# A change to a kernel

A Trainium2 kernel in Tile for eight cores. Each change is traced through the code before it is run; then its result is given, and at the end why.

## The inputs

From the reference program:

~~~python
D_MODEL = 1024
BATCH = 1
SEQ = 256
DEPTH = 2
D_MIX = D_MODEL
RG_WIDTH = D_MIX // 2
RG_BLOCKS = 8
RG_BLOCK = RG_WIDTH // RG_BLOCKS
CONV_W = 4
RG_C = 8.0
A_MIN = 0.9
A_MAX = 0.999
NSA_WIDTH = D_MIX - RG_WIDTH
HEAD_DIM = 64
N_HEADS = NSA_WIDTH // HEAD_DIM
N_KV = 2
HPG = N_HEADS // N_KV
KV_WIDTH = N_KV * HEAD_DIM
ROPE_DIM = HEAD_DIM // 4
ROPE_THETA = 500000.0
CMP_LEN = 32
CMP_STRIDE = 16
CMP_HIDDEN = 2 * HEAD_DIM
SEL_LEN = 64
SEL_TOPN = 16
WINDOW = 512
N_BRANCH = 3
Q_BLOCK = 128
EPS = 1e-6
NEG = -1e30
BIG = 1e30
N_IN = 2 * RG_WIDTH + 2 * NSA_WIDTH + 6 * KV_WIDTH + N_BRANCH * N_HEADS
kernel_name = "hybrid_rglru_nsa_parallel_heads"
_drawn_inputs = setup_float32
def setup_float32(seed: int = 0) -> dict:
    key = jax.random.key(0)
    ks = jax.random.split(key, 20)
    f32 = jnp.float32
    n = jax.random.normal
    a0 = jax.random.uniform(ks[10], (DEPTH, RG_WIDTH), f32, A_MIN, A_MAX)
    s0 = a0 ** (1.0 / RG_C)
    return {
        "x": n(ks[0], (BATCH, SEQ, D_MODEL), f32),
        "norm_g": 1.0 + 0.02 * n(ks[1], (DEPTH, D_MODEL), f32),
        "w_in": n(ks[2], (DEPTH, D_MODEL, N_IN), f32) * D_MODEL ** -0.5,
        "conv_w": n(ks[3], (DEPTH, CONV_W, RG_WIDTH), f32) * CONV_W ** -0.5,
        "conv_b": 0.01 * n(ks[4], (DEPTH, RG_WIDTH), f32),
        "rg_wr": n(ks[5], (DEPTH, RG_BLOCKS, RG_BLOCK, RG_BLOCK), f32) * RG_BLOCK ** -0.5,
        "rg_br": 0.01 * n(ks[6], (DEPTH, RG_WIDTH), f32),
        "rg_wi": n(ks[7], (DEPTH, RG_BLOCKS, RG_BLOCK, RG_BLOCK), f32) * RG_BLOCK ** -0.5,
        "rg_bi": 0.01 * n(ks[8], (DEPTH, RG_WIDTH), f32),
        "rg_lambda": jnp.log(s0) - jnp.log1p(-s0),
        "q_norm_g": 1.0 + 0.02 * n(ks[9], (DEPTH, HEAD_DIM), f32),
        "k_norm_g": 1.0 + 0.02 * n(ks[11], (DEPTH, N_BRANCH, HEAD_DIM), f32),
        "cmp_pe_k": 0.02 * n(ks[12], (DEPTH, CMP_LEN, HEAD_DIM), f32),
        "cmp_w1_k": n(ks[13], (DEPTH, CMP_LEN * HEAD_DIM, CMP_HIDDEN), f32) * (CMP_LEN * HEAD_DIM) ** -0.5,
        "cmp_w2_k": n(ks[14], (DEPTH, CMP_HIDDEN, HEAD_DIM), f32) * CMP_HIDDEN ** -0.5,
        "cmp_pe_v": 0.02 * n(ks[15], (DEPTH, CMP_LEN, HEAD_DIM), f32),
        "cmp_w1_v": n(ks[16], (DEPTH, CMP_LEN * HEAD_DIM, CMP_HIDDEN), f32) * (CMP_LEN * HEAD_DIM) ** -0.5,
        "cmp_w2_v": n(ks[17], (DEPTH, CMP_HIDDEN, HEAD_DIM), f32) * CMP_HIDDEN ** -0.5,
        "w_out": n(ks[18], (DEPTH, D_MIX, D_MODEL), f32) * D_MIX ** -0.5,
    }
def setup_float32(seed=0):
    import zlib
    import numpy as np
    out = dict(_drawn_inputs(seed))
    spreads = {}
    factors = {'norm_g': 5.013,
     'rg_br': 8.0,
     'rg_bi': 8.0,
     'q_norm_g': 8.0,
     'k_norm_g': 8.0,
     'cmp_pe_k': 8.0,
     'cmp_pe_v': 8.0,
     'conv_b': 2.727}
    for name, (base, spread) in spreads.items():
        noise = np.random.default_rng([zlib.crc32(name.encode()), seed]).standard_normal(out[name].shape)
        drawn = base * np.exp(spread * noise) if base else spread * noise
        out[name] = __import__('jax').numpy.asarray(drawn.astype(out[name].dtype))
    for name, factor in factors.items():
        out[name] = (out[name] * factor).astype(out[name].dtype)
    return out
def setup_inputs():
    return {k: jnp.asarray(v).astype(jnp.bfloat16) for k, v in setup_float32(0).items()}
~~~

## The kernel

This version passes the check below. Parts that the changes do not touch are left out, as marked.

~~~python
import numpy as np
import ml_dtypes
import concourse.bass as bass
from concourse import mybir
BF = mybir.dt.bfloat16
F32 = mybir.dt.float32
F32R = mybir.dt.float32r
AF = mybir.ActivationFunctionType
ALU = mybir.AluOpType
AX = mybir.AxisListType
G8 = [list(range(8))]
EPS = 1e-6
CLAMP = -43.0
def input_shard_spec():
    return {}
def _tables():
    pos = np.arange(256, dtype=np.float64)
    inv = 500000.0 ** (-np.arange(8, dtype=np.float64) / 8)
    ch = np.arange(128) % 64
    def cs(p):
        c = np.ones((128, len(p)))
        s = np.zeros((128, len(p)))
        for i in range(128):
            if ch[i] < 16:
                a = p * inv[ch[i] % 8]
                c[i], s[i] = np.cos(a), np.sin(a)
        return c, s
    C, S = cs(pos)
    Cc, Sc = cs(np.arange(16) * 16.0 + 31.0)
    f = np.concatenate([C, Cc, S, Sc], axis=1)[:16].astype(np.float32)
    rot = np.zeros((128, 128))
    for m in range(128):
        if ch[m] < 8:
            rot[m + 8, m] = -1.0
        elif ch[m] < 16:
            rot[m - 8, m] = 1.0
    ident = np.eye(128)
    mask = np.where(np.arange(128)[None, :] <= np.arange(128)[:, None], 0.0, -1e30)
    t = np.arange(256)
    ce = np.arange(16) * 16 + 31
    cm = np.where(((ce[None, :] <= t[:, None]) | (t[:, None] < 31)) & (np.arange(16)[None, :] < 15), 0.0, -1e30)
    b = np.concatenate([ident, rot, mask, mask.T, cm[:128], cm[128:],
                        (t >= 31).astype(float).reshape(2, 128).T], axis=1).astype(ml_dtypes.bfloat16)
    return f, b, cm.T.astype(ml_dtypes.bfloat16)
def kernel(tc, ins, outs):
# ... lines 46 to 50 left out
    c_dr = nc.inline_tensor(c_np, name="tabc")
    sp, po, ve, sc, pe = nc.sync, nc.gpsimd, nc.vector, nc.scalar, nc.tensor
    pid = nc.partition_id()
    grp = pid // 4
    qtr = pid % 4
    from contextlib import ExitStack
    with ExitStack() as st:
        P = st.enter_context(tc.sbuf_pool(name="sb", bufs=1))
        PP = st.enter_context(tc.psum_pool(name="ps", bufs=7))
        PW = st.enter_context(tc.psum_pool(name="pw", bufs=1))
        cnt = [0]
        def sb(shape, dt, name):
            cnt[0] += 1
            return P.tile(shape, dt, name=f"{name}_{cnt[0]}")
        def ps(shape, name, dt=F32):
            cnt[0] += 1
            return PP.tile(shape, dt, name=f"{name}_{cnt[0]}", tag="ps")
        act = sc.activation
        sc.preload_act_table_set("natural_log_exp_and_others")
        def wsrc(l, lo, n):
            return ins["w_in"][l, :, bass.ds(lo, n)].rearrange("(k p) n -> p k n", p=128)
        dma = sp.dma_start
        def pair(l, name, lo, step):
            w = sb([128, 8, 128], BF, name)
            for a in range(2):
                LD.append(dma(out=w[:, :, a * 64:(a + 1) * 64], in_=wsrc(l, lo + a * step, 64)))
            return w
        LD = []
        x_nat = sb([128, 2, 1024], BF, "xnat")
        tb = sb([128, 546], BF, "tb")
        cmT_b = sb([16, 256], BF, "cmT")
        rowsg = sb([16, 128], BF, "rowsg")
        rowsa = sb([6, 128], BF, "rowsa")
        rows2 = sb([96, 128], BF, "rows2")
        lamr = sb([16, 64], BF, "lamr")
        cs_t = sb([128, 544], F32, "cs")
        pe_rows = sb([64, 128], BF, "perows")
        xown = sb([128, 2, 128], BF, "xown")
        wr_b = sb([64, 2, 2, 64], BF, "wrb")
        W = [dict(), dict()]
        for l in range(2):
            W[l]["w1"] = sb([128, 32, 64], BF, "w1bd")
            W[l]["w2"] = sb([64, 4, 128], BF, "w2")
        xsrc = ins["x"][0].rearrange("(t p) d -> p t d", p=128)
        dma(out=x_nat[:, :, 0:512], in_=xsrc[:, :, 0:512])
        dma(out=tb[:, 0:128], in_=b_dr[:, 0:128])
        dma(out=rowsg[:], in_=ins["norm_g"].rearrange("l (k p) -> (l k) p", p=128))
        dma(out=x_nat[:, :, 512:1024], in_=xsrc[:, :, 512:1024])
        po.memset(rows2[:], 0.0)
        po.memset(cs_t[:, 0:272], 1.0)
        po.memset(cs_t[:, 272:544], 0.0)
        po.dma_start(out=rows2[0:64, 0:64], in_=ins["conv_w"].rearrange("l k (b c) -> (l k b) c", c=64))
        for r0, a, n in [(64, 0, "conv_b"), (80, 0, "rg_bi"), (80, 1, "rg_br")]:
            po.dma_start(out=rows2[r0:r0 + 16, a * 64:a * 64 + 64], in_=ins[n].rearrange("l (b c) -> (l b) c", c=64))
        po.dma_start(out=lamr[:], in_=ins["rg_lambda"].rearrange("l (b c) -> (l b) c", c=64))
        wz = sb([128, 256], BF, "wz")
        ve.memset(wz[:], 0.0)
# ... lines 108 to 118 left out
        chls = [sb([128, 3 - l, 256], BF, "ch") for l in range(2)]
        kc_t = sb([128, 16], F32R, "kct")
        Z0 = sb([128, 256], F32, "Z0")
        O1 = sb([128, 128], F32, "O1")
        ve.memset(Z0[:], 0.0)
# ... lines 124 to 131 left out
        for b in range(2):
            ve.tensor_copy(qz[b][hv[1 - b]], Z0[hv[1 - b]])
        ve.tensor_copy(vv[:, :, :, 64:66], O1[:, 0:8].rearrange("p (a b c) -> p a b c", a=2, b=2))
        ve.tensor_copy(vc[:, 64:66], O1[0:16, 0:2])
        ve.memset(rowsa[:], 0.0)
        ve.memset(W[0]["w1"][0:64, :, 32:64], 0.0)
        ve.memset(W[0]["w1"][64:128, :, 0:32], 0.0)
        po.memset(W[0]["w2"][:], 0.0)
        for l in range(2):
            po.memset(chls[l][:, 2 - l], 0.0)
        def load_w1(l):
            for a, n in enumerate(["cmp_w1_k", "cmp_w1_v"]):
                LD.append(dma(out=W[l]["w1"][a * 64:(a + 1) * 64, :, a * 32:(a + 1) * 32],
                              in_=ins[n][l, :, bass.ds(qtr * 32, 32)].rearrange("(j c) h -> c j h", c=64)))
        def load_w2(l):
            LD.append(dma(out=W[l]["w2"][0:32, :, 0:64], in_=ins["cmp_w2_k"][l].rearrange("(r p) c -> p r c", p=32)))
            LD.append(dma(out=W[l]["w2"][32:64, :, 64:128], in_=ins["cmp_w2_v"][l].rearrange("(r p) c -> p r c", p=32)))
        def load_gn(l):
            wg = sb([128, 8, 128], BF, "wg")
            for a, lo in enumerate((pid * 64 + 512, pid * 64 + 2304)):
                LD.append(dma(out=wg[:, :, a * 64:(a + 1) * 64], in_=wsrc(l, lo, 64)))
            W[l]["g"] = wg
            wn = sb([128, 8, 132], BF, "wn")
            for a in range(2):
                LD.append(dma(out=wn[:, :, a * 64:(a + 1) * 64], in_=wsrc(l, grp * 64 + 1920 + 256 * a, 64)))
            LD.append(dma(out=wn[:, :, 128:131], in_=wsrc(l, pid * 3 + 2816, 3)))
            W[l]["n"] = wn
        def load_o(l):
            src = ins["w_out"][l, :, bass.ds(pid * 128, 128)]
            wa = sb([64, 8, 128], BF, "wa")
            LD.append(dma(out=wa[:], in_=src[0:512].rearrange("(r p) n -> p r n", p=64)))
            wb = sb([128, 4, 128], BF, "wb")
            for a in range(4):
                LD.append(dma(out=wb[:, a], in_=src[512:1024].rearrange("(r a p) n -> a r p n", a=4, p=16)[a]))
            W[l]["o"] = (wa, wb)
        W[0]["kc"] = pair(0, "wkc", grp * 64 + 1536, 128)
        dma(out=pe_rows[:, 0:64], in_=ins["cmp_pe_k"].rearrange("l j c -> (l j) c"))
        dma(out=pe_rows[:, 64:128], in_=ins["cmp_pe_v"].rearrange("l j c -> (l j) c"))
        W[0]["xq"] = pair(0, "wxq", pid * 64, 1024)
        for a in range(2):
            dma(out=cs_t[a * 64:a * 64 + 16], in_=f_dr[:, :])
        dma(out=tb[:, 128:546], in_=b_dr[:, 128:546])
        dma(out=rowsa[0:2, 64:128], in_=ins["q_norm_g"][:, :])
        dma(out=rowsa[2:4], in_=ins["k_norm_g"][:, 1:3].rearrange("l a c -> l (a c)"))
        dma(out=rowsa[4:6, 0:64], in_=ins["k_norm_g"][:, 0])
        load_w1(0)
        W[0]["k"] = pair(0, "wk", grp * 64 + 1792, 256)
        load_gn(0)
        load_w2(0)
        dma(out=cmT_b[:], in_=c_dr[:, :])
        load_o(0)
        dma(out=xown[:], in_=ins["x"][0, :, bass.ds(pid * 128, 128)].rearrange("(t p) d -> p t d", p=128))
        for a, n in enumerate(["rg_wi", "rg_wr"]):
            po.dma_start(out=wr_b[:, :, a], in_=ins[n][:, bass.ds(pid, 1)].rearrange("l o c d -> c (l o) d"))
        def hold(lds, inst, why):
            for i in lds:
                tc.add_manual_dep(i.ins, inst.ins.name, mybir.DependencyInfo(mybir.DependencyClass.Sync, mybir.DependencyReason.DATA), reason=why)
        with tc.manual_schedule(engines={mybir.EngineType.PE, mybir.EngineType.Activation, mybir.EngineType.DVE}):
            C, Cc, S, Sc = cs_t[:, 0:256], cs_t[:, 256:272], cs_t[:, 272:528], cs_t[:, 528:544]
            ident_b, mask_b, maskT_b, cm_b = tb[:, 0:128], tb[:, 256:384], tb[:, 384:512], tb[:, 512:544]
            ve.tensor_copy(id_r, ident_b)
            def mm(o, a, b, first=False, last=False):
                return pe.matmul(o, a, b, start=first, stop=last, skip_group_check=True)
            pw = PW.tile([128, 256], F32, name="pw")
            def warm(n):
                for _ in range(n):
                    mm(pw[:], wz[:, 0:128], wz[:], True, True)
# ... lines 199 to 205 left out
            def square(a, t, v):
                xx = x_nat[:, t, a * 512:(a + 1) * 512]
                if v:
                    ve.tensor_tensor_reduce(junk2[:], xx, xx, 1.0, 0.0, ALU.mult, ALU.add, ssh[:, a, t:t + 1])
                else:
                    act(junk[:], xx, AF.Square, accum_out=ssh[:, a, t:t + 1])
            colg = sb([128, 16], F32, "colg")
            ve.tensor_copy(colg[:], rp[:])
            square(0, 0, False)
            square(0, 1, True)
            xh = sb([128, 8, 256], BF, "xh")
            xl = sb([128, 8, 256], BF, "xl")
            for k in range(8):
# ... lines 219 to 223 left out
                g = colg[:, k:k + 1]
                act(xh[:, k], xp[:], AF.Copy, scale=g)
                ve.scalar_tensor_tensor(xl[:, k], xp[:], g, xh[:, k], op0=ALU.mult, op1=ALU.subtract)
            square(1, 0, False)
            square(1, 1, False)
            cola = sb([128, 6], F32, "cola")
            cols = sb([128, 12], F32, "cols")
            sp8, sp16 = sb([128, 2], F32, "sp8"), sb([128, 2], F32, "sp16")
            gown = sb([128, 1], F32, "gown")
            lam, nab, lw, sp1 = lamr[:], sb([16, 64], F32, "nab"), sb([16, 128], F32R, "lw"), sb([16, 64], F32, "sp1")
            X = {}
            def lamA():
                ve.tensor_copy(lw[:, 0:64], Z0[0:16, 0:64])
                ve.tensor_scalar(sp1[:], lam, -1.0, 0.0, op0=ALU.mult, op1=ALU.max)
                ve.scalar_tensor_tensor(nab[:], lam, -1.0, lam, op0=ALU.mult, op1=ALU.min)
            def lamB():
                act(nab[:], nab[:], AF.Exp)
                act(nab[:], nab[:], AF.Ln, bias=1.0)
            def lamC():
                ve.tensor_tensor(lw[:, 64:128], sp1[:], nab[:], op=ALU.add)
            def trC():
                X["l"] = ps([128, 16], "setl")
                mm(X["l"][:], lw[:], id_r[0:16, 0:16], True, True)
            def lamD():
                for d, s in ((sp8, -8.0), (sp16, -16.0)):
                    ve.tensor_scalar(d[64:128], X["l"][64:128].rearrange("p (l b) -> p l b", b=8)[:, :, bass.ds(pid, 1)].rearrange("p l b -> p (l b)"), s, None, op0=ALU.mult)
            def trA():
                X["a"] = ps([128, 160], "seta", BF)
                pe.transpose(X["a"][:, 0:64], pe_rows[:], ident_b[0:64, 0:64])
                pe.transpose(X["a"][:, 64:160], rows2[:], ident_b[0:96, 0:96])
            def cpA():
                for l in range(2):
                    ve.tensor_copy(chls[l][:, 2 - l, 0:32], X["a"][:, 32 * l:32 * l + 32])
                ve.tensor_copy(cols[:], X["a"][:, 64:160].rearrange("p (a b) -> p a b", b=8)[:, :, bass.ds(pid, 1)].rearrange("p a b -> p (a b)"))
                ve.tensor_copy(gown[:], colg[:, bass.ds(pid + 8, 1)])
            def trB():
                X["b"] = ps([128, 6], "setb", BF)
                pe.transpose(X["b"][:], rowsa[:], ident_b[0:6, 0:6])
            def cpB():
                ve.tensor_copy(cola[:], X["b"][:])
            ir = tb[:, 0:256].rearrange("p (a n) -> p a n", a=2)
            def rope_consts(l, cola, e):
                T = {}
                gq = sb([128, 1], F32, "gq")
                T["k"] = sb([128, 2, 128], F32R, "kIR")
                T["q"] = sb([128, 2, 128], F32R, "qIR")
                e.tensor_scalar(T["k"][:], ir, cola[:, 2 + l:3 + l], None, op0=ALU.mult)
                e.tensor_scalar(gq[:], cola[:, l:l + 1], 0.125, None, op0=ALU.mult)
                e.tensor_scalar(T["q"][:].rearrange("p a (b n) -> p a b n", b=2), ir[:, :, 64:128].unsqueeze(2).broadcast_to([128, 2, 2, 64]),
                                gq[:], None, op0=ALU.mult)
                return T
            def cmp_consts(l, cola, T, e):
                T["c"] = sb([64, 2, 64], F32R, "cIR")
                e.tensor_scalar(T["c"][:], ir[0:64, :, 0:64], cola[0:64, 4 + l:5 + l], None, op0=ALU.mult)
            def rg_consts(l, cols, T, e):
                T["cd"] = sb([64, 4, 64], F32R, "cd")
                e.tensor_tensor(T["cd"][:], ident_b[0:64, 0:64].unsqueeze(1).broadcast_to([64, 4, 64]),
                                cols[0:64, 4 * l:4 * l + 4].unsqueeze(2).broadcast_to([64, 4, 64]), op=ALU.mult)
                T["wr"] = sb([64, 2, 64], F32R, "wrr")
                po.tensor_copy(T["wr"][:], wr_b[:, l])
            def gather(name, dst, src, pat="R p f -> S p R f", sizes=None):
                with tc.collective(replica_groups=G8, shared_outs=[dst], sems=1, stream=name) as cc:
                    (rs,) = cc.sems
                    inc = cc.remote_dma_broadcast_einops(dst, src, remote_sem=rs, repeat=pat, sizes=sizes)
                    cc.wait_inc(rs, inc, acquire=[dst])
            class L:
                pass
            def layer(l, xs, ssq, T):
                D = W[l]
# ... lines 293 to 295 left out
                def op(f):
                    ops[f.__name__] = f
                    return f
                def tile(name, shape, dt=F32):
                    t = sb(shape, dt, name)
                    setattr(o, name, t)
                    return t
                def ptile(name, shape):
                    t = ps(shape, name)
                    setattr(o, name, t)
                    return t
                def proj(pt, w, lo=0, hi=None, nx=len(xs)):
                    tot = 8 * nx
                    hi = tot if hi is None else hi
                    i0 = None
                    for n in range(lo, hi):
                        i = mm(pt, w[:, n % 8], xs[n // 8][:, n % 8], n == 0, n == tot - 1)
                        i0 = i0 or i
                    return i0
                ln_, rn, te = tile("ln", [128, 2]), tile("rn", [128, 2], F32R), tile("te", [128, 2], F32R)
                rnf = rn[:].bitcast(F32)
                @op
                def stats():
                    act(ln_[:], ssq[:], AF.Ln, scale=1.0 / 1024, bias=epsb[:])
                    act(rn[:], ln_[:], AF.Exp, scale=-0.5)
                @op
                def te_():
                    ve.tensor_scalar(te[:], ssq[:], EPS / 1024, EPS * EPS, op0=ALU.mult, op1=ALU.add)
                @op
                def pc():
                    ptile("pc", [128, 256])
                    o.first = proj(o.pc[:], D["kc"])
                @op
                def rb():
                    ptile("rb", [128, 256])
                    for t in range(2):
                        mm(o.rb[:, t * 128:(t + 1) * 128], rn[:, t:t + 1].broadcast_to([128, 128]), id_r, t == 0, True)
                @op
                def rstd():
                    act(tile("rstd", [128, 256])[:], o.rb[:], AF.Copy)
                chl = chls[l]
                ch, cl = chl[:, 0], chl[:, 1]
                @op
                def c32():
                    ve.tensor_tensor(tile("c32", [128, 256])[:], o.pc[:], o.rstd[:], op=ALU.mult)
                @op
                def chi():
                    if two:
                        act(ch, o.c32[:], AF.Copy)
                    else:
                        ve.tensor_tensor(ch, o.pc[:], o.rstd[:], op=ALU.mult)
                @op
                def clo():
                    ve.tensor_tensor(cl, o.c32[:], ch, op=ALU.subtract)
                @op
                def pk():
                    proj(ptile("pk", [128, 256])[:], D["k"])
                @op
                def px():
                    proj(ptile("px", [128, 256])[:], D["xq"])
                @op
                def pxa():
                    proj(ptile("px", [128, 256])[:], D["xq"], 0, 4 * len(xs))
                @op
                def pxb():
                    proj(o.px[:], D["xq"], 4 * len(xs))
                def head(i, n):
                    z = "pk" if i == 0 else "px"
                    sq, t1, t2, rk = (tile(m + n, [128, 256], d) for m, d in (("sq", F32R), ("t1", F32R), ("t2", F32R), ("rk", F32)))
                    def f_sq():
                        act(sq[:], getattr(o, z)[:], AF.Square)
                    def f_t1():
                        ve.tensor_tensor(t1[:], getattr(o, z)[:], C, op=ALU.mult)
                    def f_t2():
                        ve.tensor_tensor(t2[:], getattr(o, z)[:], S, op=ALU.mult)
                    def f_pm():
                        pm = ptile("pm" + n, [128, 256])
                        mm(pm[:], (blk_r, blkq_r)[i], sq[:], True)
                        for t in range(2):
                            mm(pm[:, t * 128:(t + 1) * 128], te[:, t:t + 1].broadcast_to([128, 128]), id_r, False, True)
                    def f_pr():
                        pr = ptile("pr" + n, [128, 256])
                        for a, tt in enumerate((t1, t2)):
                            mm(pr[:], T[n][:, a], tt[:], a == 0, a == 1)
                    def f_ln():
                        act(rk[:], getattr(o, "pm" + n)[:], AF.Ln)
                    def f_ex():
                        act(rk[:], rk[:], AF.Exp, scale=-0.5)
# ... lines 384 to 387 left out
                kht = tile("kh", [128, 256], F32R)
                @op
                def kh():
                    ve.tensor_tensor(kht[:], o.prk[:], rkk[:], op=ALU.mult)
                @op
                def qz0():
                    ve.tensor_tensor(qz[0][hv[0]], o.prq[hv[0]], rkq[hv[0]], op=ALU.mult)
                @op
                def qz1():
                    ve.tensor_tensor(qz[1][hv[1]], o.prq[hv[1]], rkq[hv[1]], op=ALU.mult)
                @op
                def H():
                    ns = len(xs) + 1
                    ph = ptile("ph", [64, ns, 16])
                    s4 = chl[:].rearrange("p s (n j) -> p s n j", j=16)
                    for j in range(32):
                        if j < 16:
                            mm(ph[:], D["w1"][:, j], s4[:, :, 0:16, j], j == 0, False)
                        else:
                            mm(ph[:, :, 0:15], D["w1"][:, j], s4[:, :, 1:16, j - 16], False, j == 31)
                hct, hg, hpt = tile("hc", [64, 16]), tile("hg", [64, 16]), tile("hp", [64, 16], F32R)
# ... lines 409 to 411 left out
                @op
                def hc():
                    ve.tensor_copy(cst[:], o.ph[:, len(xs), 0:1])
                    if two:
                        ve.tensor_reduce(hz[:], o.ph[:, 0:2].rearrange("p s n -> p n s"), op=ALU.add, axis=AX.X)
                        o.hz_ = hz[:]
                    else:
                        o.hz_ = o.ph[:, 0]
                    ve.tensor_scalar(hct[:], o.hz_, cst[:], CLAMP, op0=ALU.add, op1=ALU.max)
                def sig(nm, out_, in_, shape):
                    e = tile("e" + nm, shape)
                    ops[nm + "1"] = lambda: act(e[:], in_, AF.Exp, scale=-1.0)
                    ops[nm + "2"] = lambda: act(e[:], e[:], AF.Ln, bias=1.0)
                    ops[nm + "3"] = lambda: act(out_, e[:], AF.Exp, scale=-1.0)
                sig("h", hg[:], hct[:], [64, 16])
                @op
                def hpay():
                    ve.scalar_tensor_tensor(hpt[:], o.hz_, cst[:], hg[:], op0=ALU.add, op1=ALU.mult)
                    gather(f"h{l}", hall[:], hpt[:])
                w2r = tile("w2r", [64, 4, 128], F32R)
                @op
                def w2c():
                    po.tensor_copy(w2r[:], D["w2"][:])
                @op
                def hsel():
                    o.hs_i = ve.tensor_copy(hst[:], hall[:, bass.ds(grp * 4, 4)])
                @op
                def kcv():
                    pkc, pvc = ptile("pkc", [64, 16]), ptile("pvc", [16, 64])
                    for i in range(4):
                        mm(pkc[:], w2r[:, i, 0:64], hst[:, i], i == 0, i == 3)
                    for i in range(4):
                        mm(pvc[:], hst[:, i], w2r[:, i, 64:128], i == 0, i == 3)
                sqct, tcs, rkct = tile("sqc", [64, 16], F32R), [tile("tc" + str(a), [64, 16], F32R) for a in range(2)], tile("rkc", [64, 16])
                @op
                def sqc():
                    act(sqct[:], o.pkc[:], AF.Square)
                @op
                def tcx():
                    ve.tensor_tensor(tcs[0][:], o.pkc[:], Cc[0:64], op=ALU.mult)
                    ve.tensor_tensor(tcs[1][:], o.pkc[:], Sc[0:64], op=ALU.mult)
                @op
                def kcm():
                    pcm = ptile("pcm", [64, 2, 16])
                    mm(pcm[:, 0], blk_r[0:64, 0:64], sqct[:], True, True)
                    for a in range(2):
                        mm(pcm[:, 1], T["c"][:, a], tcs[a][:], False, a == 1)
                @op
                def rkc():
                    act(rkct[:], o.pcm[:, 0], AF.Ln, bias=epsb[0:64])
                    act(rkct[:], rkct[:], AF.Exp, scale=-0.5)
                @op
                def kct():
                    ve.tensor_tensor(kc_t[0:64], o.pcm[:, 1], rkct[:], op=ALU.mult)
                @op
                def vcc():
                    ve.tensor_copy(vc[:, 0:64], o.pvc[:])
                @op
                def G():
                    proj(ptile("pg", [128, 256])[:], D["g"])
                @op
                def Ga():
                    proj(ptile("pg", [128, 256])[:], D["g"], 0, 4, 1)
                @op
                def Gb():
                    proj(o.pg[:], D["g"], 4, 8, 1)
                gtt, gct, gst = tile("gt", [128, 256]), tile("gc", [128, 256]), tile("gs", [128, 256])
                @op
                def gt():
                    ve.tensor_tensor(gtt[:], o.pg[:], o.rstd[:], op=ALU.mult)
                @op
                def gc():
                    po.tensor_scalar(gct[:], gtt[:], CLAMP, None, op0=ALU.max)
                @op
                def gcv():
                    ve.tensor_scalar(gct[:], gtt[:], CLAMP, None, op0=ALU.max)
                sig("g", gst[:], gct[:], [128, 256])
                @op
                def gs():
                    po.tensor_tensor(gst[:], gst[:], gtt[:], op=ALU.mult)
                @op
                def gsv():
                    ve.tensor_tensor(gst[:], gst[:], gtt[:], op=ALU.mult)
                @op
                def zxm():
                    ve.tensor_tensor(zx[:, 4:260], o.px[0:64], o.rstd[0:64], op=ALU.mult)
                @op
                def conv():
                    pcv = ptile("pcv", [64, 256])
                    for k in range(4):
                        mm(pcv[:], T["cd"][:, k], zx[:, k + 1:k + 257], k == 0, k == 3)
                xct, rit, rst = tile("xc", [64, 256], F32R), tile("ri", [128, 256]), tile("rs", [128, 256])
                @op
                def xc():
                    act(xct[:], o.pcv[:], AF.Identity, bias=cols[0:64, 8 + l:9 + l])
                @op
                def pri():
                    mm(ptile("pri", [128, 256])[:], T["wr"][:].rearrange("p a b -> p (a b)"), xct[:], True, True)
                @op
                def ri():
                    ve.tensor_scalar(rit[:], o.pri[:], cols[:, 10 + l:11 + l], CLAMP, op0=ALU.add, op1=ALU.max)
                sig("r", rst[:], rit[:], [128, 256])
                at, a2t, gxt, ut, ht = (tile(n, [64, 256]) for n in ("a", "a2", "gx", "u", "h"))
                @op
                def a2e():
                    act(a2t[:], rst[64:128], AF.Exp, scale=sp16[64:128, l:l + 1])
                @op
                def a2l():
                    act(a2t[:], a2t[:], AF.Ln, scale=-1.0, bias=oneb[0:64])
                @op
                def a2x():
                    act(a2t[:], a2t[:], AF.Exp, scale=0.5)
                @op
                def ae():
                    act(at[:], rst[64:128], AF.Exp, scale=sp8[64:128, l:l + 1])
                @op
                def gx():
                    po.tensor_tensor(gxt[:], rst[0:64], xct[:].bitcast(F32), op=ALU.mult)
                @op
                def gxv():
                    ve.tensor_tensor(gxt[:], rst[0:64], xct[:].bitcast(F32), op=ALU.mult)
                @op
                def u():
                    ve.tensor_tensor(ut[:], a2t[:], gxt[:], op=ALU.mult)
                @op
                def scan():
                    ve.tensor_tensor_scan(ht[:], at[:], ut[:], 0.0, op0=ALU.mult, op1=ALU.add)
                Yat, Ybt = tile("Ya", [64, 256], BF), tile("Yb", [64, 256], BF)
                YA, YB = tile("YA", [64, 8, 256], BF), tile("YB", [128, 4, 256], BF)
                @op
                def Ya():
                    ve.tensor_tensor(Yat[:], ht[:], gst[0:64], op=ALU.mult)
                    gather(f"a{l}", YA[:], Yat[:])
                def proj_n(t):
                    if t == 0:
                        ptile("pn", [128, 2, 132])
                    for n in range(8):
                        mm(o.pn[:, t, 0:131], xs[0][:, n, t * 128:(t + 1) * 128], D["n"][:, n, 0:131], n == 0 and t == 0, n == 7)
                ops["N0"] = lambda: proj_n(0)
                ops["N1"] = lambda: proj_n(1)
                def vvx(t):
                    act(vv[:, t, :, 0:64], o.pn[:, t, 0:128].rearrange("p (a b) -> p a b", a=2), AF.Copy, scale=rnf[:, t:t + 1])
                def vvd(t):
                    ve.tensor_scalar(vv[:, t, :, 0:64], o.pn[:, t, 0:128].rearrange("p (a b) -> p a b", a=2), rnf[:, t:t + 1], None, op0=ALU.mult)
                for t in range(2):
                    ops[f"vv{t}"] = lambda t=t: vvx(t)
                    ops[f"vd{t}"] = lambda t=t: vvd(t)
                bgt, sgt = tile("bg", [128, 2, 3]), tile("sg", [128, 2, 3])
                @op
                def bg():
                    for t in range(2):
                        ve.tensor_scalar(bgt[:, t], o.pn[:, t, 128:131], rnf[:, t:t + 1], CLAMP, op0=ALU.mult, op1=ALU.max)
                sig("b", sgt[:], bgt[:], [128, 2, 3])
                @op
                def sgv():
                    ve.tensor_tensor(sgt[:, :, 0], sgt[:, :, 0], tb[:, 544:546], op=ALU.mult)
                nb = tile("nb", [128, 2, 2], F32R)
                def S_(t):
                    kk = 128 * (t + 1)
                    s_ps = ptile(f"S{t}", [128, 2, kk])
                    for b in range(2):
                        mm(s_ps[:, b], qz[b][:, t * 128:kk], kht[:, 0:kk], b == 0)
                    for b in range(2):
                        mm(s_ps[:, b, t * 128:kk], ident_b, mask_b, False, True)
                pts = [tile(f"PT{c}", [128, 2, 256 - 128 * c], F32R) for c in range(2)]
                def T_(c):
                    s_T = ptile(f"T{c}", [128, 2, 256 - 128 * c])
                    for b in range(2):
                        mm(s_T[:, b], kht[:, c * 128:(c + 1) * 128], qz[b][:, c * 128:256], b == 0)
                    for b in range(2):
                        mm(s_T[:, b, 0:128], ident_b, maskT_b)
                def Tn_(c):
                    s_T = getattr(o, f"T{c}")
                    for t in range(c, 2):
                        for b in range(2):
                            mm(s_T[:, b, (t - c) * 128:(t - c + 1) * 128], nb[:, t, b:b + 1].broadcast_to([128, 128]), id_r, False, True)
# ... lines 588 to 593 left out
                @op
                def scp():
                    p = ptile("scp", [128, 2, 16])
                    for t in range(2):
                        mm(p[:, t], qz[0][:, t * 128:(t + 1) * 128], kc_t[:], t == 0)
                    for t in range(2):
                        mm(p[:, t], ident_b, cm_b[:, 16 * t:16 * t + 16], False, True)
                nbct, ptct = tile("nbc", [128, 2], F32R), tile("ptc", [16, 256], F32R)
                @op
                def nbc():
                    ve.tensor_reduce(nbct[:], o.scp[:], op=ALU.max, axis=AX.X, negate=True)
                @op
                def stcm():
                    p = ptile("stc", [16, 256])
                    mm(p[:], kc_t[:], qz[0][:], True)
                    mm(p[:], ident_b[0:16, 0:16], cmT_b[:])
                @op
                def stcn():
                    for t in range(2):
                        mm(o.stc[:, t * 128:(t + 1) * 128], nbct[:, t:t + 1].broadcast_to([128, 16]), id_r, False, True)
                @op
                def ptc():
                    act(ptct[:], o.stc[:], AF.Exp)
                @op
                def pvs():
                    pv = ptile("pv", [128, 2, 2, 66])
                    for b in range(2):
                        mm(pv[:, 0, b], pts[0][:, b, 0:128], vv[:, 0, b], b == 0, True)
                        mm(pv[:, 1, b], pts[0][:, b, 128:256], vv[:, 0, b])
                    for b in range(2):
                        mm(pv[:, 1, b], pts[1][:, b], vv[:, 1, b], False, True)
                @op
                def pvc2():
                    p = ptile("pvcc", [128, 2, 66])
                    for t in range(2):
                        mm(p[:, t], ptct[:, t * 128:(t + 1) * 128], vc[:], t == 0, True)
                rs2, rc2 = tile("rec", [128, 2, 2]), tile("recc", [128, 2])
                ob, obc_ = tile("ob", [128, 2, 2, 64], F32R), tile("obc", [128, 2, 64], F32R)
                @op
                def recs():
                    ve.reciprocal(rs2[:], o.pv[:, :, :, 64])
                    ve.tensor_tensor(rs2[:], rs2[:], sgt[:, :, 1:3], op=ALU.mult)
                @op
                def obs():
                    ve.tensor_tensor(ob[:], o.pv[:, :, :, 0:64], rs2[:].unsqueeze(3).broadcast_to([128, 2, 2, 64]), op=ALU.mult)
                @op
                def recc():
                    ve.reciprocal(rc2[:], o.pvcc[:, :, 64])
                    ve.tensor_tensor(rc2[:], rc2[:], sgt[:, :, 0], op=ALU.mult)
                @op
                def obc():
                    ve.tensor_tensor(obc_[:], o.pvcc[:, :, 0:64], rc2[:].unsqueeze(2).broadcast_to([128, 2, 64]), op=ALU.mult)
                @op
                def pys():
                    py = ptile("py", [64, 256])
                    for b in range(2):
                        for t in range(2):
                            mm(py[:, t * 128:(t + 1) * 128], ob[:, t, b], id_r, b == 0 and t == 0)
                @op
                def pyc():
                    for t in range(2):
                        mm(o.py[:, t * 128:(t + 1) * 128], obc_[:, t], id_r, False, True)
                @op
                def Yb():
                    ve.tensor_tensor(Ybt[:], o.py[:], gst[64:128], op=ALU.mult)
                    gather(f"b{l}", YB[:], Ybt[:], "R (a p) f -> S (R p) a f", {"p": 16})
                def run(seq):
                    for s in seq.split():
                        if s in extra:
                            extra[s]()
                            continue
                        if s[0] == "w" and s[1:].isdigit():
                            warm(int(s[1:]))
                        else:
                            ops[s]()
                return o, run
            ve.tensor_tensor(ssq[:], ssh[:, 0], ssh[:, 1], op=ALU.add)
            T0, T1, extra = {}, {}, {}
            o, run = layer(0, (xh, xl), ssq, T0)
            run("te_ stats")
            extra.update(lamA=lamA, lamB=lamB, lamC=lamC, lamD=lamD, trA=trA, trB=trB, trC=trC, cpA=cpA, cpB=cpB,
                         rgT=lambda: rg_consts(0, cols, T0, ve),
                         T0c=lambda: (T0.update(rope_consts(0, cola, ve)), cmp_consts(0, cola, T0, ve)),
                         T1c=lambda: (T1.update(rope_consts(1, cola, po)), rg_consts(1, cols, T1, po), cmp_consts(1, cola, T1, po)))
            run((
                    "w5 pc trA lamA lamB cpA lamC pxa rb pk rstd c32 rgT chi pxb trB trC t2k clo cpB T0c lamD T1c w2c sqk "
                    "H sqq t1k zxm t2q conv t1q hc Ga xc pmk h1 pmq h2 lnk prq h3 pri lnq Gb hpay ri exq N0 exk qz0 r1 "
                    "qz1 N1 r2 gt prk r3 gc hsel kh a2e kcv bg ae S1 gx vcc tcx S0 b1 vv1 b2 T0 sqc red1 a2l kcm T1 vv0 "
                    "a2x red0 rkc T1n u T0n PT1 kct g1 scp PT0 stcm nbc scan b3 stcn g2 pvs sgv g3 recs ptc gs pvc2 obs "
                    "recc pys Ya obc pyc Yb"))
            po.memset(W[1]["w1"][0:64, :, 32:64], 0.0)
            po.memset(W[1]["w1"][64:128, :, 0:32], 0.0)
            po.memset(W[1]["w2"][:], 0.0)
            ld1 = len(LD)
            W[1]["kc"] = pair(1, "wkc", grp * 64 + 1536, 128)
            W[1]["k"] = pair(1, "wk", grp * 64 + 1792, 256)
            W[1]["xq"] = pair(1, "wxq", pid * 64, 1024)
            load_w1(1)
            ld2 = len(LD)
            load_gn(1)
            load_w2(1)
            load_o(1)
            hold(LD[ld1:ld2], o.hs_i, "keep the queue short for the exchange of the hidden units")
            po_ = ps([128, 256], "po")
            wo = W[0]["o"]
            for t in range(2):
                mm(po_[:, t * 128:(t + 1) * 128], xown[:, t], ident_b, t == 0)
            warm(4)
            for r in range(8):
                mm(po_[:], wo[0][:, r], o.YA[:, r])
            warm(4)
            for r in range(4):
                mm(po_[:], wo[1][:, r], o.YB[:, r], False, r == 3)
            xph = sb([128, 256], BF, "xph")
            act(xph[:], po_[:], AF.Copy, scale=gown[:])
            xha = sb([128, 8, 256], BF, "xha")
            gather("xh", xha[:], xph[:])
            xsq = sb([128, 256], F32R, "xsq")
            act(xsq[:], po_[:], AF.Square)
            pss = ps([128, 2, 2], "pss")
            for t in range(2):
                mm(pss[:, t], xsq[:, t * 128:(t + 1) * 128], one_r[:, 0:2], t == 0, True)
            sspay = sb([128, 2], F32, "sspay")
            ve.tensor_copy(sspay[:], pss[:, :, 0])
            ssa = sb([128, 8, 2], F32, "ssa")
            gather("ss", ssa[:], sspay[:])
            x2 = sb([128, 256], F32R, "x2")
            ve.tensor_copy(x2[:], po_[:])
            warm(11)
            ssq2 = sb([128, 2], F32, "ssq2")
            o, run = layer(1, (xha,), ssq2, T1)
            ve.tensor_reduce(ssq2[:], ssa[:].rearrange("p r t -> p t r"), op=ALU.add, axis=AX.X)
            run("te_ stats w2c")
            run((
                    "pk pc t2k t1k rb sqk pxa rstd pmk chi pxb H sqq lnk zxm exk conv hc pmq t1q h1 prk xc t2q Ga h2 kh "
                    "h3 pri lnq prq hpay N0 ri exq Gb r1 qz1 qz0 N1 r2 gt r3 T0 bg T1 a2e gx hsel vv0 S1 b1 a2l kcv gc "
                    "red1 S0 sqc b2 tcx b3 a2x red0 kcm ae vcc T1n u T0n rkc sgv vv1 PT1 kct scan PT0 scp stcm g1 nbc pvs "
                    "g2 stcn recs g3 ptc obs gs pvc2 pys recc Ya obc pyc Yb"))
            hold(LD[ld2:], o.first, "keep the queue short for the exchange of x")
            wo = W[1]["o"]
            pfs = [ps([128, 128], "pf") for t in range(2)]
            for t in range(2):
                mm(pfs[t][:], x2[:, t * 128:(t + 1) * 128], id_r, True)
            warm(4)
            for t in range(2):
                for r in range(8):
                    mm(pfs[t][:], o.YA[:, r, t * 128:(t + 1) * 128], wo[0][:, r])
            warm(4)
            for t in range(2):
                for r in range(4):
                    mm(pfs[t][:], o.YB[:, r, t * 128:(t + 1) * 128], wo[1][:, r], False, r == 3)
                fin = sb([128, 128], BF, "fin")
                fa = sb([128, 8, 128], BF, "fa")
                act(fin[:], pfs[t][:], AF.Copy)
                gather(f"f{t}", fa[:], fin[:])
                sp.dma_start(out=out[0, t * 128:(t + 1) * 128], in_=fa[:].rearrange("p r f -> p (r f)"))
~~~

## The check

Each version is built for the chip and then run in the instruction-level simulator with its race detector on. The run must end, and the outputs must be finite and agree with the reference within bounds. A version can fail by a data race, a semaphore race, a deadlock, NaN or inf, wrong values, a read of memory that it has not written, or a refusal by the build. The simulator fills memory that was never written with NaN and refuses most reads of bytes that still belong to an earlier tile. Tile gives a tile its slot at its first write; tiles of one tag take their slots in the order in which the code first writes them, while other ready work may be reordered; a deadlock over slots is found when the kernel is built. The race detector takes semaphore waits and drains, with what follows from them, as order. Queue order serves between TensorE's matmuls and transposes, except in the row-tile case below; on another engine it does not order a compute instruction's write after an earlier compute instruction's read, whatever the distance. It also counts as data races, when nothing orders them, two engines on one PSUM bank and 32-partition quadrant, reads included; two matmuls from different row tiles of one tiling mode into one bank and quadrant; and two Pool instructions in which different Q7 cores both read or both write the same 16 partitions, the cores being counted from each operand's start partition. A wait on an engine's compute instruction covers its earlier compute instructions. Most reads of SBUF or PSUM bytes last written under another tensor's name are refused, padding included.

## Change 1, to the kernel above

~~~diff
--- before.py
+++ after.py
@@ -12,7 +12,7 @@
 EPS = 1e-6
 CLAMP = -43.0
 def input_shard_spec():
-    return {}
+    return {"w_out": (None, None, ("core_a", "core_b", "hbm"))}
 def _tables():
     pos = np.arange(256, dtype=np.float64)
     inv = 500000.0 ** (-np.arange(8, dtype=np.float64) / 8)
@@ -70,10 +70,10 @@
         def wsrc(l, lo, n):
             return ins["w_in"][l, :, bass.ds(lo, n)].rearrange("(k p) n -> p k n", p=128)
         dma = sp.dma_start
-        def pair(l, name, lo, step):
+        def pair(l, name, lo, step, eng=sp.dma_start):
             w = sb([128, 8, 128], BF, name)
             for a in range(2):
-                LD.append(dma(out=w[:, :, a * 64:(a + 1) * 64], in_=wsrc(l, lo + a * step, 64)))
+                LD.append(eng(out=w[:, :, a * 64:(a + 1) * 64], in_=wsrc(l, lo + a * step, 64)))
             return w
         LD = []
         x_nat = sb([128, 2, 1024], BF, "xnat")
@@ -92,6 +92,7 @@
             W[l]["w1"] = sb([128, 32, 64], BF, "w1bd")
             W[l]["w2"] = sb([64, 4, 128], BF, "w2")
         xsrc = ins["x"][0].rearrange("(t p) d -> p t d", p=128)
+        W[0]["kc"] = pair(0, "wkc", grp * 64 + 1536, 128, sc.dma_start)
         dma(out=x_nat[:, :, 0:512], in_=xsrc[:, :, 0:512])
         dma(out=tb[:, 0:128], in_=b_dr[:, 0:128])
         dma(out=rowsg[:], in_=ins["norm_g"].rearrange("l (k p) -> (l k) p", p=128))
@@ -157,14 +158,9 @@
             LD.append(dma(out=wn[:, :, 128:131], in_=wsrc(l, pid * 3 + 2816, 3)))
             W[l]["n"] = wn
         def load_o(l):
-            src = ins["w_out"][l, :, bass.ds(pid * 128, 128)]
-            wa = sb([64, 8, 128], BF, "wa")
-            LD.append(dma(out=wa[:], in_=src[0:512].rearrange("(r p) n -> p r n", p=64)))
-            wb = sb([128, 4, 128], BF, "wb")
-            for a in range(4):
-                LD.append(dma(out=wb[:, a], in_=src[512:1024].rearrange("(r a p) n -> a r p n", a=4, p=16)[a]))
-            W[l]["o"] = (wa, wb)
-        W[0]["kc"] = pair(0, "wkc", grp * 64 + 1536, 128)
+            wo = sb([128, 2, 4, 128], BF, "wo")
+            LD.append(dma(out=wo[:], in_=ins["w_out"][l].rearrange("(b p a) n -> p b (a n)", b=2, a=4)))
+            W[l]["o"] = wo
         dma(out=pe_rows[:, 0:64], in_=ins["cmp_pe_k"].rearrange("l j c -> (l j) c"))
         dma(out=pe_rows[:, 64:128], in_=ins["cmp_pe_v"].rearrange("l j c -> (l j) c"))
         W[0]["xq"] = pair(0, "wxq", pid * 64, 1024)
@@ -174,8 +170,8 @@
         dma(out=rowsa[0:2, 64:128], in_=ins["q_norm_g"][:, :])
         dma(out=rowsa[2:4], in_=ins["k_norm_g"][:, 1:3].rearrange("l a c -> l (a c)"))
         dma(out=rowsa[4:6, 0:64], in_=ins["k_norm_g"][:, 0])
+        W[0]["k"] = pair(0, "wk", grp * 64 + 1792, 256)
         load_w1(0)
-        W[0]["k"] = pair(0, "wk", grp * 64 + 1792, 256)
         load_gn(0)
         load_w2(0)
         dma(out=cmT_b[:], in_=c_dr[:, :])
@@ -233,14 +229,15 @@
             lam, nab, lw, sp1 = lamr[:], sb([16, 64], F32, "nab"), sb([16, 128], F32R, "lw"), sb([16, 64], F32, "sp1")
             X = {}
             def lamA():
-                ve.tensor_copy(lw[:, 0:64], Z0[0:16, 0:64])
-                ve.tensor_scalar(sp1[:], lam, -1.0, 0.0, op0=ALU.mult, op1=ALU.max)
-                ve.scalar_tensor_tensor(nab[:], lam, -1.0, lam, op0=ALU.mult, op1=ALU.min)
+                po.tensor_copy(lw[:, 0:64], Z0[0:16, 0:64])
+                po.tensor_scalar(sp1[:], lam, -1.0, 0.0, op0=ALU.mult, op1=ALU.max)
+                po.tensor_scalar(nab[:], lam, -1.0, None, op0=ALU.mult)
+                po.tensor_tensor(nab[:], nab[:], lam, op=ALU.min)
             def lamB():
                 act(nab[:], nab[:], AF.Exp)
                 act(nab[:], nab[:], AF.Ln, bias=1.0)
             def lamC():
-                ve.tensor_tensor(lw[:, 64:128], sp1[:], nab[:], op=ALU.add)
+                po.tensor_tensor(lw[:, 64:128], sp1[:], nab[:], op=ALU.add)
             def trC():
                 X["l"] = ps([128, 16], "setl")
                 mm(X["l"][:], lw[:], id_r[0:16, 0:16], True, True)
@@ -532,16 +529,19 @@
                     ve.tensor_tensor(gxt[:], rst[0:64], xct[:].bitcast(F32), op=ALU.mult)
                 @op
                 def u():
+                    po.tensor_tensor(ut[:], a2t[:], gxt[:], op=ALU.mult)
+                @op
+                def uv():
                     ve.tensor_tensor(ut[:], a2t[:], gxt[:], op=ALU.mult)
                 @op
                 def scan():
                     ve.tensor_tensor_scan(ht[:], at[:], ut[:], 0.0, op0=ALU.mult, op1=ALU.add)
                 Yat, Ybt = tile("Ya", [64, 256], BF), tile("Yb", [64, 256], BF)
-                YA, YB = tile("YA", [64, 8, 256], BF), tile("YB", [128, 4, 256], BF)
+                YA, YB = tile("YA", [128, 4, 256], BF), tile("YB", [128, 4, 256], BF)
                 @op
                 def Ya():
                     ve.tensor_tensor(Yat[:], ht[:], gst[0:64], op=ALU.mult)
-                    gather(f"a{l}", YA[:], Yat[:])
+                    gather(f"a{l}", YA[:], Yat[:], "R (p a) f -> S (R p) a f", {"a": 4})
                 def proj_n(t):
                     if t == 0:
                         ptile("pn", [128, 2, 132])
@@ -656,7 +656,7 @@
                 @op
                 def Yb():
                     ve.tensor_tensor(Ybt[:], o.py[:], gst[64:128], op=ALU.mult)
-                    gather(f"b{l}", YB[:], Ybt[:], "R (a p) f -> S (R p) a f", {"p": 16})
+                    gather(f"b{l}", YB[:], Ybt[:], "R (p a) f -> S (R p) a f", {"a": 4})
                 def run(seq):
                     for s in seq.split():
                         if s in extra:
@@ -672,15 +672,15 @@
             o, run = layer(0, (xh, xl), ssq, T0)
             run("te_ stats")
             extra.update(lamA=lamA, lamB=lamB, lamC=lamC, lamD=lamD, trA=trA, trB=trB, trC=trC, cpA=cpA, cpB=cpB,
-                         rgT=lambda: rg_consts(0, cols, T0, ve),
-                         T0c=lambda: (T0.update(rope_consts(0, cola, ve)), cmp_consts(0, cola, T0, ve)),
+                         rgT=lambda: rg_consts(0, cols, T0, po),
+                         T0c=lambda: (T0.update(rope_consts(0, cola, po)), cmp_consts(0, cola, T0, po)),
                          T1c=lambda: (T1.update(rope_consts(1, cola, po)), rg_consts(1, cols, T1, po), cmp_consts(1, cola, T1, po)))
             run((
-                    "w5 pc trA lamA lamB cpA lamC pxa rb pk rstd c32 rgT chi pxb trB trC t2k clo cpB T0c lamD T1c w2c sqk "
-                    "H sqq t1k zxm t2q conv t1q hc Ga xc pmk h1 pmq h2 lnk prq h3 pri lnq Gb hpay ri exq N0 exk qz0 r1 "
-                    "qz1 N1 r2 gt prk r3 gc hsel kh a2e kcv bg ae S1 gx vcc tcx S0 b1 vv1 b2 T0 sqc red1 a2l kcm T1 vv0 "
-                    "a2x red0 rkc T1n u T0n PT1 kct g1 scp PT0 stcm nbc scan b3 stcn g2 pvs sgv g3 recs ptc gs pvc2 obs "
-                    "recc pys Ya obc pyc Yb"))
+                    "w5 pc trA pxa lamA trB rb pk cpB lamB cpA T0c rstd c32 chi pxb clo sqk t1k H t2k rgT sqq t1q zxm pmq "
+                    "hc prk lnq conv t2q h1 exq pmk h2 prq h3 lnk w2c N0 hpay qz0 exk lamC N1 qz1 xc kh pri bg S1 ri b1 "
+                    "T1 b2 hsel red1 S0 b3 r1 trC kcv red0 r2 T1n lamD vd1 T0 r3 vd0 sqc T0n a2e gx tcx kcm a2l Ga rkc Gb "
+                    "a2x kct PT0 gt scp u stcm PT1 nbc gcv ae stcn sgv vcc pvs g1 scan g2 ptc recs g3 pvc2 obs gs recc "
+                    "pys obc Ya pyc Yb T1c"))
             po.memset(W[1]["w1"][0:64, :, 32:64], 0.0)
             po.memset(W[1]["w1"][64:128, :, 0:32], 0.0)
             po.memset(W[1]["w2"][:], 0.0)
@@ -699,11 +699,11 @@
             for t in range(2):
                 mm(po_[:, t * 128:(t + 1) * 128], xown[:, t], ident_b, t == 0)
             warm(4)
-            for r in range(8):
-                mm(po_[:], wo[0][:, r], o.YA[:, r])
+            for r in range(4):
+                mm(po_[:], wo[:, 0, r], o.YA[:, r])
             warm(4)
             for r in range(4):
-                mm(po_[:], wo[1][:, r], o.YB[:, r], False, r == 3)
+                mm(po_[:], wo[:, 1, r], o.YB[:, r], False, r == 3)
             xph = sb([128, 256], BF, "xph")
             act(xph[:], po_[:], AF.Copy, scale=gown[:])
             xha = sb([128, 8, 256], BF, "xha")
@@ -723,12 +723,12 @@
             ssq2 = sb([128, 2], F32, "ssq2")
             o, run = layer(1, (xha,), ssq2, T1)
             ve.tensor_reduce(ssq2[:], ssa[:].rearrange("p r t -> p t r"), op=ALU.add, axis=AX.X)
-            run("te_ stats w2c")
+            run("te_ stats")
             run((
-                    "pk pc t2k t1k rb sqk pxa rstd pmk chi pxb H sqq lnk zxm exk conv hc pmq t1q h1 prk xc t2q Ga h2 kh "
-                    "h3 pri lnq prq hpay N0 ri exq Gb r1 qz1 qz0 N1 r2 gt r3 T0 bg T1 a2e gx hsel vv0 S1 b1 a2l kcv gc "
-                    "red1 S0 sqc b2 tcx b3 a2x red0 kcm ae vcc T1n u T0n rkc sgv vv1 PT1 kct scan PT0 scp stcm g1 nbc pvs "
-                    "g2 stcn recs g3 ptc obs gs pvc2 pys recc Ya obc pyc Yb"))
+                    "pc pxa rb pk rstd chi pxb t1k H t2k zxm t2q conv sqq hc sqk Ga t1q h1 pmk h2 xc pmq h3 lnk prq hpay "
+                    "lnq pri w2c Gb exq ri prk exk qz1 N0 r1 kh r2 N1 hsel qz0 r3 kcv vd0 a2e gx bg S1 vd1 sqc S0 a2l tcx "
+                    "red1 T0 a2x kcm b1 red0 T1 b2 gt rkc T1n T0n vcc ae gc kct PT1 scp stcm PT0 nbc u stcn g1 pvs scan "
+                    "b3 ptc g2 pvc2 sgv recs g3 recc gs obs obc pys Ya pyc Yb"))
             hold(LD[ld2:], o.first, "keep the queue short for the exchange of x")
             wo = W[1]["o"]
             pfs = [ps([128, 128], "pf") for t in range(2)]
@@ -736,12 +736,12 @@
                 mm(pfs[t][:], x2[:, t * 128:(t + 1) * 128], id_r, True)
             warm(4)
             for t in range(2):
-                for r in range(8):
-                    mm(pfs[t][:], o.YA[:, r, t * 128:(t + 1) * 128], wo[0][:, r])
+                for r in range(4):
+                    mm(pfs[t][:], o.YA[:, r, t * 128:(t + 1) * 128], wo[:, 0, r])
             warm(4)
             for t in range(2):
                 for r in range(4):
-                    mm(pfs[t][:], o.YB[:, r, t * 128:(t + 1) * 128], wo[1][:, r], False, r == 3)
+                    mm(pfs[t][:], o.YB[:, r, t * 128:(t + 1) * 128], wo[:, 1, r], False, r == 3)
                 fin = sb([128, 128], BF, "fin")
                 fa = sb([128, 8, 128], BF, "fa")
                 act(fin[:], pfs[t][:], AF.Copy)
~~~

### Trace

1. Hunks, in order.
- `input_shard_spec`: `w_out` is split on its last axis over three names.
- `pair`: new `eng` parameter.
- `W[0]["kc"]` is loaded first, on the Activation queue.
- `load_o`: one tile `wo [128,2,4,128]` replaces `wa`/`wb`, loaded by one DMA.
- The `wk` load moves before `load_w1(0)`.
- `lamA`/`lamC` move to Pool; the fused negate-min becomes two instructions.
- `u` moves to Pool; `uv` is defined and unused.
- `YA` becomes `[128,4,256]`, and both Y gathers use `(p a)`, a=4.
- `rgT`, `T0c` move to Pool.
- Both run strings are reordered, touching the 7 slots of tag `ps`; `T1c` goes last, and layer 1's `w2c` moves inside.
- The output-projection loops shrink from 8+4 to 4+4 matmuls, in both layers.

2. Shard spec. Does the local slice belong to this core's columns? `xown` still takes `bass.ds(pid * 128, 128)` of `x`, so shard number must equal `pid`. The Trainium skill's architecture overview pairs NC0+NC1, NC2+NC3 on one HBM stack, so `hbm` as the last and fastest name is the low bit of the core number. That agrees with `pid` order, but the mapping itself is not in the printed lines. It stays as residual risk.

3. `load_o`. With 128 local columns, `"(b p a) n -> p b (a n)"` has 1024 = 2*128*4 rows, and step a (128 elements) continues n, so the merge is contiguous. Does `[128,2,512]` into `wo[:]` of `[128,2,4,128]` fit? The flat order is the same, and the removed code already paired `wb[:, a]` `[128,128]` with an `[8,16,128]` source. Content: `wo[p,b,a,:]` is row 512b + 4p + a.

4. Gathers. `Yat` row i = 4p + a goes to partition 16R + p, slot a, with p inferred as 64/4 = 16. R=0,p=0,a=0 gives channel 0 in `YA[0,0]`; R=3,p=5,a=2 gives channel 192+22=214 in `YA[53,2]`, and 4*53+2 = 214. R=7,p=15,a=3 gives 511 in `YA[127,3]`. This equals the row of `wo[:,0,a]`. `YB` follows with 512 added.

5. Does the new pattern step partitions in a later dim of the DMA? The source in its own order is 64 successive partitions of 256 elements; the destination is 16 partitions of 4 runs of 256, in the same flat order. So one access pattern led by partitions on each side suffices. The old `(a p)` pattern was the harder one: its partition index ran inside a. All 128 partitions of `YA` are written, since 8*16 = 128.

6. Projections. `mm(po_[:], wo[:, 0, r], o.YA[:, r])` has K=128, M=128, N=256. In the final stage `o.YA[:, r, t*128:(t+1)*128]` is the stationary `[128,128]` and `wo[:, 0, r]` the moving one. `first` stays on the `xown` and `x2` matmuls, and `r == 3` of b=1 still closes. Four slots cover 512 rows each. Space shrinks: `wa`+`wb` 3072 bytes to 2048, `YA` 4096 to 2048.

7. `pair` with `sc.dma_start`. `W`, `LD`, `grp` exist before the call. A plain load issued from ACT is HWDGE by the Trainium skill's DMA page. The call is outside the manual schedule and `wkc` is written by nothing else. LD slices for `hold` use `ld1`, `ld2` taken by `len`, so shorter lists shift harmlessly.

8. Holds. Could `LD[ld2:]` waiting on `o.first` form a cycle? `o.first` is set in `pc`, which is the first op of the new layer 1 string; it needs `xha` and `W[1]["kc"]`, which lies in `ld1:ld2`, held only on `hs_i`. `w2c`, `Ga`, `N0` need later loads and all come after `pc`. No cycle.

9. Pool operands. `lamA`: `lw`, `Z0[0:16]`, `sp1`, `nab`, `lam` are all SBUF, start partition 0. `-lam` then min with `lam` equals the old fused result. `rg_consts`, `rope_consts`, `cmp_consts` read `cols`, `cola`, `tb`, not PSUM, and ran on Pool already for layer 1. `u` reads `a2t`, `gxt` from partition 0. Do different Q7 cores touch one 16-partition group? Every new operand starts at 0, so among these operands core k keeps its own group; dependencies get Tile's waits.

10. Layer 0 string, producers before readers. `trB`→`cpB`→`T0c`; `trA`→`cpA`→`rgT` before `conv` (`T["cd"]`) and `pri` (`T["wr"]`). `cpA` fills `chls[0][:,2]` before `H`. `lamA`, `lamB`, `lamC`, `trC`, `lamD`, then `a2e` and `ae`. `exq` before `qz0`; `exk` before `kh`; N0 and N1 before `bg`, `vd1`, `vd0`. `red1` before `T1n`, `red0` before `T0n`. `rkc`→`kct`→`scp`; `vcc` before `pvc2`; `b3`→`sgv`→`recs`, `recc`; `u`, `ae` before `scan`; `gs` before `Ya`. Every read has a writer ahead.

11. `vd0`/`vd1` replace `vv0`/`vv1`: `ve.tensor_scalar` from PSUM with `rnf` `[128,1]`, one PSUM tensor input, the same product; legal.

12. Slots, layer 0, seven banks. First writes: pc, seta, px, setb, rb, pk (6), `ph` 7th. Then pmq, prk, pcv, pmk, prq: pc, seta, setb and rb are read before `H` can run, and px, pk, ph soon after. Middle: at `kcv` the only tile held by later PE work is `T1` (until `T1n`), plus pkc. At `pcm`: T1, T0, pvc held, pkc going. At pg: `PT0`, `PT1` sit after `rkc` on ACT with `T0n` and `T1n` already issued, so neither waits on Ga. Late: stc, pv, pvcc, py with pvc freed by `vcc` after `nbc`. At most about five are held.

13. Layer 1 string. `chi` writes `ch`, `chls[1][:,1]` was set in `cpA`, then `H`. `conv`→`xc`→`pri`→`ri`→`r1`. `prq`, `exq` before `qz1`, `qz0`; `kh`, both qz before `S1`. `hpay`→`hsel`→`kcv`, with `w2c` earlier. `sqc`, `tcx` before `kcm`; `vcc` before `pvc2`; `gx`, `a2x` before `u`; `b3` before `sgv`. `hpay` reads `o.ph[:,0]`, so ph lives until then.

14. Slots, layer 1: pc, px, rb, pk, ph, pcv, pg make seven. `pmk` needs one free: pc, rb are freed by `chi`, `rstd`, required by `H`. pg stays held until `gt`, after `red0`; at `S0` held are pg and pvc, with pn, pkc, S1 releasing through `vd0 bg vd1 tcx red1`, none behind later PE work. T0, pcm, T1 then fit.

15. `T1c` last in the string: `T1` is filled before layer 1's `prq`, `conv` and `kcm` are traced, and its Pool writes touch fresh tiles. The left-out definitions of `S0`, `red`, `PT` keep their names.

16. Weighing. No order, slot, shape or operand fault follows. The riskiest new access is the sharded `w_out` read against `YA`/`YB`; rows close by 4(16R+p)+a, while columns rest on the shard order equalling `pid`. The forecast is a pass, with wrong values as the alternative.

Verdict before the run: it passes the check (chance of passing: 82 in 100).

### Result

The version was refused by the build.

~~~text
AssertionError: tensor_tensor on nc.gpsimd: min with in0 dt.float32, in1 dt.bfloat16 and out dt.float32 has no Pool-engine datapath: with a floating-point out the Pool engine runs only pow, or add, subtract and mult on floating-point inputs (neuron-cc: NCC_IBIR766 "the Pool engine only supports pow/add/subtract/mult for float TensorTensor", or NCC_IXCG966 / NCC_IXCG083 when in0 is a 32- or 64-bit integer); use nc.vector.tensor_tensor
~~~

## Trying a fix

The build refuses a Pool `tensor_tensor` with op min, `in0` float32, `in1` bfloat16 and float32 out. The printed line that fits is `po.tensor_tensor(nab[:], nab[:], lam, op=ALU.min)` in `lamA`: `nab` is F32, and `lam` is `lamr[:]`, a BF tile. The change split the vector engine's fused multiply and min in two and moved both to Pool, whose `tensor_tensor` for a float output runs only pow, add, subtract and mult. Other `tensor_tensor` calls moved there, in `lamC`, `u` and `rg_consts`, use add or mult. A repair must supply -|lam| with permitted operations. `sp1` already holds max(-lam, 0), so -2*sp1 - lam is lam for negative lam and -lam otherwise. This keeps the work on Pool, where returning the line to the vector engine would undo it.

~~~diff
--- before.py
+++ after.py
@@ -232,6 +232,6 @@
                 po.tensor_copy(lw[:, 0:64], Z0[0:16, 0:64])
                 po.tensor_scalar(sp1[:], lam, -1.0, 0.0, op0=ALU.mult, op1=ALU.max)
-                po.tensor_scalar(nab[:], lam, -1.0, None, op0=ALU.mult)
-                po.tensor_tensor(nab[:], nab[:], lam, op=ALU.min)
+                po.tensor_scalar(nab[:], sp1[:], -2.0, None, op0=ALU.mult)
+                po.tensor_tensor(nab[:], nab[:], lam, op=ALU.subtract)
             def lamB():
                 act(nab[:], nab[:], AF.Exp)
~~~

Subtract on floating-point inputs is on the message's permitted list, and mixed bfloat16 and float32 operands already occur in Pool's `rg_consts` for layer 1. Doubling is exact, and the difference is exactly lam or -lam, so the values stay. Every operand starts at partition 0 on 16 partitions, and no tile is added. The refusal came before later parts were tested: the `w_out` shard order and the reordered slots of tag `ps` remain the main risks. Chance of passing: 82 in 100.

The patched version passed the check.

The run confirms that the refusal is gone and that the values stay within bounds; it did not run on a chip. The patch cures the fault with the work still on Pool, and adds no instruction. It gives up only the independence of `nab` from `sp1`: the new multiply waits for the `sp1` line. The shard order of `w_out` and the reordered strings passed with it. No other printed Pool `tensor_tensor` uses an operation outside the permitted set.

## Why change 1 failed

The deciding rule is the one that the message states: the permitted operations depend on the engine, the instruction form and the dtypes of output and inputs, and the build refuses any other combination. Before the change the minimum was the second operation of a fused `ve.scalar_tensor_tensor` on the vector engine, so the Pool rule never applied to it.

On a chip. The build refuses this version, so no program exists and nothing reaches a chip.

The trace in hindsight. Step 9 visited the right line and closed it wrongly: it checked that the operands are in SBUF at start partition 0 and that "`-lam` then min with `lam` equals the old fused result", which is arithmetic, not legality. That Pool takes a minimum of two tensors was assumed. The printed code gave a warning: every printed Pool `tensor_tensor` in the passing kernel is a `mult` (`gs`, `gx` and `rg_consts(1, cols, T1, po)`), and its one printed `max` on Pool, in `gc`, is a `tensor_scalar` against a constant. The new line was thus the only tensor-tensor minimum on that engine. A warning is not the rule, which had to be known.

Step 12's list of the first seven banks is right. Its middle part never counts `setl`, which `trC` writes just before `kcv` and which is held until `lamD` reads it. It also calls `T1` the only tile held by later PE work at `kcv`, yet `pvc`, written there, is read by `vcc` only behind `nbc`, which needs the later `scp`. By the order of the string, `pn`, `T1`, `S0`, `setl`, `pkc` and `pvc` are open at `kcv`: six of the seven banks, not about five. The patched version passes with that string, so the miscount led to no failure. Step 16's "No order, slot, shape or operand fault follows" falls with step 9, and its named risk, the order of the `w_out` shards, was not a fault.

To carry over. When a change moves a Vector instruction to Pool or splits a fused one, check each resulting operation with its form and dtypes against what Pool accepts: a float `tensor_tensor` there takes pow, add, subtract or mult, not `min`.
